# A change to a kernel

A Trainium2 kernel in raw Bass. Each change is traced through the code before it is run; then its result is given, and at the end why.

## The inputs

From the reference program:

~~~python
D_MODEL = 1024
BATCH = 1
SEQ = 512
DEPTH = 2
GRID_W = 64
CTX_LEN = 256
INNER = 2 * D_MODEL
NA_HEADS = 16
NA_DIM = D_MODEL // NA_HEADS
NA_WIDTH = NA_HEADS * NA_DIM
NA_WIN_H = 8
NA_WIN_W = 16
ML_HEADS = 4
ML_DIM = D_MODEL // ML_HEADS
ML_WIDTH = ML_HEADS * ML_DIM
ML_CHUNK = 64
HG_HEADS = 16
HG_KDIM = 128
HG_VDIM = INNER // HG_HEADS
HG_KW = HG_HEADS * HG_KDIM
HG_VW = HG_HEADS * HG_VDIM
HG_CHUNK = 32
ROPE_BASE = 10000.0
EPS = 1e-6
N_AB = (DEPTH + 1) // 2
N_C = DEPTH // 2
AB_SIZES = (NA_WIDTH,) * 4 + (ML_WIDTH,) * 5 + (4 * ML_HEADS,)
C_SIZES = (HG_KW, HG_KW, HG_KW, HG_VW, HG_VW)
AB_IN = sum(AB_SIZES)
C_IN = sum(C_SIZES)
F32 = jnp.float32
DEPTH_2 = 1
CONV_WIDTH = 512
CONV_K = 3
N_HEADS = 8
HEAD_DIM = 64
ATTN_WIDTH = N_HEADS * HEAD_DIM
Q_BLOCK = 128
N_GROUPS = 4
EXPERTS_PER_GROUP = 8
N_EXPERTS = N_GROUPS * EXPERTS_PER_GROUP
TOP_K_IN_GROUP = 2
D_EXPERT = 256
IN_COLS = 3 * CONV_WIDTH + 3 * ATTN_WIDTH + N_HEADS + 2 * D_MODEL
def setup_inputs(seed=0):
    out = dict(first_inputs(seed))
    for name, value in second_inputs(seed + 1).items():
        if name != "x":
            out[name + "_2"] = value
    return out
def setup_inputs(seed=0):
    import zlib
    import numpy as np
    out = dict(_drawn_inputs(seed))
    spreads = {}
    factors = {'q_norm_a': 8.0,
     'k_norm_a': 8.0,
     'rpb_a': 25.435,
     'h_norm_b': 6.044,
     'lb_c': 4.504,
     'h_norm_c': 4.923,
     'norm1_w_2': 5.942,
     'b_forget_2': 37.48,
     'q_norm_w_2': 64.0,
     'k_norm_w_2': 64.0,
     'norm2_w_2': 28.477,
     'b_router_group_2': 59.367,
     'b_router_expert_2': 64.0}
    for name, (base, spread) in spreads.items():
        noise = np.random.default_rng([zlib.crc32(name.encode()), seed]).standard_normal(out[name].shape)
        drawn = base * np.exp(spread * noise) if base else spread * noise
        out[name] = jnp.asarray(drawn.astype(out[name].dtype))
    for name, factor in factors.items():
        out[name] = (out[name] * factor).astype(out[name].dtype)
    return out
~~~

## The kernel

This version passes the check below. Parts that the changes do not touch are left out, as marked.

~~~python
from contextlib import ExitStack
from itertools import islice
import numpy as np
import concourse.bass as bass
from concourse import mybir
F32 = mybir.dt.float32
I32 = mybir.dt.int32
U32 = mybir.dt.uint32
ALU = mybir.AluOpType
ACT = mybir.ActivationFunctionType
AX_X = mybir.AxisListType.X
P = 128
D = 1024
KD = D // P
SEQ, CTX = 512, 256
LT, CT = SEQ // P, CTX // P
NT = LT + CT
NTOK = SEQ + CTX
EPS = 1e-6
NEG = -1e30
GRID_W, GRID_H = 64, SEQ // 64
# ... lines 22 to 27 left out
UK = 3 * COLS
ML_HEADS, ML_DIM = 4, 256
# ... lines 30 to 61 left out
    def ps(self, name, shape=(P, 512)):
        return self.stack.enter_context(self.nc.psum_tensor(f"{self.name}_{name}", list(shape), F32))
    def sem(self, name):
        self.sems.append(self.nc.alloc_semaphore(f"{self.name}_{name}"))
        return self.sems[-1]
def first_head(k, yT):
    flat = k["xs"][:, :, :].rearrange("p t d -> p (t d)")
    room = yT[:, :, :].rearrange("p c n -> p (c n)")[:, 8 * NTOK:8 * NTOK + KD * 2 * ML_DIM]
# ... lines 70 to 82 left out
HALF_TOK = NTOK // 2
GLA_TILE = (0, 1, 3, 4, 2, 5)
def spare_columns(k, n0, n):
    return k["yT"][:, n0:n0 + n, SEQ:NTOK]
# ... lines 87 to 93 left out
def stage_attention_a(nc, a, k, yT):
    HD = 64
    HALF, NEAR = P // 2, 2 * P
    KINDS = {0: (0, [(2, 6)]), 1: (NEAR, [(2, 5), (1, 2)]), 2: (NEAR, [(2, 5), (1, 2)]), 3: (2 * NEAR, [(0, 4)])}
    ORDER = [*range(LT, NT), *range(LT)]
    OPENING = (0, 0)
# ... lines 100 to 103 left out
    with Stage(nc, "na") as s:
# ... lines 105 to 115 left out
        u_rev, bias = s.sb("u_rev", [P, 2, GRID_H, UK]), s.sb("bias", [P, 2, 3 * NEAR])
# ... lines 117 to 119 left out
        m_near, m_ctx, nm, sums, rinv = (s.sb(n, [P, NT, 2]) for n in ("m_near", "m_ctx", "nm", "sums", "rinv"))
# ... lines 121 to 125 left out
        NCH, CG, GATE = 512, 32, 2 * KD
# ... lines 127 to 132 left out
        room = sc[:, :, :].rearrange("p h c -> p (h c)")
# ... lines 134 to 139 left out
        w_in = [s.sem(f"w_in{u}") for u in range(2)]
# ... lines 141 to 623 left out
def stage_mlstm(nc, a, k, yT):
    DH, KB = ML_DIM, ML_DIM // P
    NU = NT
    HEADS = range(ML_HEADS)
    SECTIONS = ((4, 5), (6,), (7, 8))
    LEAD = [(c, j) for c in range(2) for j in range(NT)]
    OPENING = [(0, 0, j) for j in range(NT)] + [(0, 2, 0)]
    SPLIT = (1, 1, 2, 1, 2, 2, 3)
    ADA = [(ML_HEADS - 1, 3, b) for b in range(6)]
    NCH, CG = 512, 32
# ... lines 634 to 642 left out
    with Stage(nc, "ml") as s:
# ... lines 644 to 648 left out
        ab = [s.sb(f"ab{d}", [P, NTOK]) for d in range(2)]
# ... lines 650 to 664 left out
        g, t0, t1 = flat[:, 0:NTOK], flat[:, NTOK:2 * NTOK], v_room[:, 0:NTOK]
# ... lines 666 to 675 left out
        proj, turn, o_ps = [s.ps(f"proj{u}") for u in range(2)], s.ps("turn"), s.ps("o")
# ... lines 677 to 681 left out
        w_in = [s.sem(f"w_in{c}") for c in range(3)]
# ... lines 683 to 689 left out
        (zeroed, gates_ready, g_ready, ln_ready, a_ready, bm_ready, em_ready, rows_ready, rows_turned, cols_ready) = (
            s.sem(n) for n in ("zeroed", "gates_ready", "g_ready", "ln_ready", "a_ready", "bm_ready", "em_ready",
                               "rows_ready", "rows_turned", "cols_ready"))
# ... lines 693 to 706 left out
        order = OPENING + [g for i in HEADS for n in range(NU + 1) for g in following(i, n)]
# ... lines 708 to 710 left out
        with nc.Block() as block:
# ... lines 712 to 897 left out
            def _(act):
# ... lines 899 to 932 left out
                def decays(i, n):
# ... lines 934 to 938 left out
                    for d, ranges in enumerate(([fwd_range(n)], bwd_ranges(n))):
                        bias = k["m_cols"][:, n, d, i:i + 1]
# ... lines 941 to 959 left out
                def store_y(i, t):
                    act.wait_ge(y_turned, i * NU + t + 1)
                    tok = (t - CT) * P if t >= CT else SEQ + t * P
                    for b in range(KB):
                        row = ROW["h_norm_b"] + i * KB + b
                        act.activation(yT[:, KD + i * KB + b, tok:tok + P], turn[:, b * P:(b + 1) * P], ACT.Copy,
                                       scale=k["vecT"][:, row:row + 1])
# ... lines 967 to 981 left out
                for i in HEADS:
                    for n in range(NU + 1):
                        left = iter(following(i, n))
# ... lines 985 to 1046 left out
            def _(dve):
# ... lines 1048 to 1178 left out
                for i in HEADS:
                    for n in range(NU + 1):
                        left = iter(following(i, n))
# ... lines 1182 to 1203 left out
def stage_gla(nc, a, k, yT):
# ... lines 1205 to 1209 left out
    OPENING = (0, 0)
    with Stage(nc, "gla") as s:
# ... lines 1212 to 1222 left out
        qq, kk = [s.sb(f"qq{n}", [P, 2, SEQ]) for n in range(2)], [s.sb(f"kk{n}", [P, 2, SEQ]) for n in range(2)]
# ... lines 1224 to 1233 left out
        bank = [s.ps(f"bank{n}") for n in range(8)]
        lev, o_ps, t_ps = bank[0:2], bank[2], bank[3]
        f_ps, q_ps = [bank[n][:, 0:HALF_TOK] for n in (4, 5, 7)], bank[6]
        izc_ps, iz_ps = bank[4], (bank[5], bank[6])
        KH = KD // 2
        early, late = slice(0, HALF_TOK), slice(HALF_TOK, NTOK)
        h11, h12, h21, h22 = (k["hT"][:, c0:c0 + KH, to] for c0 in (0, KH) for to in (early, late))
        t1, t2, t3, t4 = (k["xs"][:, :, :].rearrange("p t d -> p (t d)")[:, n * KH * HALF_TOK:(n + 1) * KH * HALF_TOK]
                          .rearrange("p (c n) -> p c n", c=KH) for n in range(4))
        w11, w21, w12, w22 = (wf[:, c0:c0 + KH, x, :] for c0 in (0, KH) for x in range(2))
        sums = [spare_columns(k, 8 + 2 * n, 2).rearrange("p s (t c) -> p s t c", t=2) for n in range(4)]
        s1, s2, s3, s4 = ((lambda c, x=x: x[:, c // 2, c % 2, :]) for x in sums)
        lat = k["hT"][:, :, :].rearrange("p k (s n) -> p k s n", s=2)[:, :, :, 0:SEQ // 2]
        M1, M6, M2, M5, M7, M3, M4 = range(7)
        PRODUCTS = {M1: (0, lambda c: w11[:, c, :], h11), M6: (1, s2, t2), M2: (0, lambda c: w12[:, c, :], h21),
                    M5: (2, s1, t1), M7: (1, s3, t3), M3: (2, s4, h22), M4: (1, lambda c: w22[:, c, :], t4)}
        OPENS = (M1, M6, M5)
# ... lines 1251 to 1256 left out
        m1_stored, sums_ready, turned_in, u2_ready, u3_ready, c22_ready, c12_ready, c21_ready = (s.sem(n) for n in (
# ... lines 1258 to 1283 left out
        with nc.Block() as block:
# ... lines 1285 to 1322 left out
            def _(pe):
                def project_f(h, m):
# ... lines 1325 to 1337 left out
                    b, left, right = PRODUCTS[m]
                    for c in range(KH):
                        mm = pe.matmul(f_ps[b], left(c), right[:, c, :], start=m in OPENS and c == 0, stop=c == KH - 1,
                                       skip_group_check=m not in OPENS)
# ... lines 1342 to 1358 left out
                def project_iz(h, t):
# ... lines 1360 to 1363 left out
                    to, tok = slice(t % 2 * 2 * P, t % 2 * 2 * P + 2 * P), GLA_TILE[t]
# ... lines 1365 to 1384 left out
                def turn(h, last=False):
                    x = h[1]
                    p = following(h)
                    def level(n):
# ... lines 1389 to 1395 left out
                        for t in range(LT):
                            to = slice(t * P, (t + 1) * P)
# ... lines 1398 to 1466 left out
                    for t in range(LT):
                        to = slice(t * P, (t + 1) * P)
# ... lines 1469 to 1482 left out
            def _(act):
# ... lines 1484 to 1540 left out
                def take_iz(h, n):
                    act.wait_ge(iz_ready, at(h, 2, n + 1))
                    ps = iz_ps[n][:, :].rearrange("p (t x c) -> p t x c", t=2, x=2)
# ... lines 1544 to 1558 left out
                def turn(h, last=False):
# ... lines 1560 to 1601 left out
                    act.activation(yT[:, bass.ds(h[0] * 2 + h[1], 1), 0:SEQ].squeeze(1), t_ps[:, :], ACT.Copy,
                                   scale=hn[:, 0:1]).then_inc(yT_stored, 1)
# ... lines 1604 to 1632 left out
            def _(dve):
# ... lines 1634 to 1666 left out
                def store_f(h, g):
                    x = h[1] % 2
                    dve.wait_ge(sig_ready, at(h, 2, min(g, 1) + 1))
                    if g == 2:
                        to, u = f_ctx[:, :, :].rearrange("p d (s n) -> p (d s) n", s=2), u_f[:, :, SEQ // 2:HALF_TOK]
                    else:
                        to = decay[x][:, 1 - g, 0:SEQ].rearrange("p (s n) -> p s n", s=2)
                        u = u_f[:, 2 * g:2 * g + 2, 0:SEQ // 2]
                    dve.tensor_scalar(to, u, lbh[:, 1:2], lbh[:, 0:1], ALU.mult, ALU.add).then_inc(f_stored, 1)
# ... lines 1676 to 1709 left out
                def extend(h, z, n, first, step, done):
                    x = h[1] % 2
                    w, off, nb = LEVELS[n - 1], OFF[n - 1], SEQ // LEVELS[n - 1]
                    to = active(z[x], w, 0, SEQ)
                    by = bass.AP(decay[x][:, :, :].tensor, off + first, [[2 * PYR, P], [2, nb // 2], [step, 2], [0, w]])
                    dve.tensor_tensor(to, to, by, ALU.mult).then_inc(done, 1)
# ... lines 1716 to 1737 left out
                def turn(h, last=False):
# ... lines 1739 to 1772 left out
                    for n in range(3):
# ... lines 1774 to 1776 left out
                        for d in range(2):
                            t, to, m = (n, n + 1, n) if d == 0 else (3 - n, 2 - n, 2 - n)
                            up = dve.scalar_tensor_tensor(
                                out=st[:, d, to, :], in0=st[:, d, t, :], scalar=decay[x][:, 1 - d, OFF[NW] + t:OFF[NW] + t + 1],
                                in1=(t_ps, lev[0])[d][:, m * P:(m + 1) * P], op0=ALU.mult, op1=ALU.add)
                    up.then_inc(states_ready, 1)
# ... lines 1783 to 1794 left out
                    for t in range(LT):
                        up = dve.scalar_tensor_tensor(out=y[:, t, :], in0=o_ps[:, t * P:(t + 1) * P], scalar=rstd[:, t:t + 1],
                                                      in1=zs[x][:, t, :], op0=ALU.mult, op1=ALU.mult)
                    up.then_inc(y_ready, 1)
# ... lines 1799 to 1802 left out
def stage_router(nc, a, k, o):
# ... lines 1804 to 1806 left out
    with Stage(nc, "router") as s:
# ... lines 1808 to 1815 left out
        both, place, far = s.sb("both", [P, LT + 1, NE]), s.sb("place", [P, LT, NE]), s.sb("far", [P, LT, NE])
# ... lines 1817 to 1827 left out
        diff_ready, exp_ready, group_ready, group_exp = (
            s.sem(n) for n in ("diff_ready", "exp_ready", "group_ready", "group_exp"))
        iota_p, pair_first, code_of = o.table[:, 0:128], o.table[:, 128:128 + PAIRS + 1], o.table[:, 153:153 + NC]
        e64, block_ids, own_p = o.table[:, 161:161 + NE], o.table[:, 193:193 + NO], o.table[:, 209:210]
        with nc.Block() as block:
# ... lines 1833 to 1845 left out
            def _(act):
                act.wait_ge(group_ready, 1)
                act.activation(ex_g[:, :, :], ex_g[:, :, :], ACT.Exp).then_inc(group_exp, 1)
                act.wait_ge(diff_ready, 1)
                act.activation(ex[:, :], dv[:, :], ACT.Exp).then_inc(exp_ready, 1)
            @block.vector
            def _(dve):
# ... lines 1853 to 1870 left out
                dve.tensor_tensor(ex_g[:, :, :], lg[:, :, :], bc(mg, NG), ALU.subtract).then_inc(group_ready, 1)
# ... lines 1872 to 1887 left out
                dve.tensor_tensor(dv[:, :], v2[:, :], v1[:, :], ALU.subtract).then_inc(diff_ready, 1)
# ... lines 1889 to 1899 left out
                dve.wait_ge(exp_ready, 1)
# ... lines 1901 to 1970 left out
        s.iota, s.before, s.table = s.sb("iota", [P, 8]), s.sb("before", [P, P]), s.sb("table", [P, 210])
# ... lines 1972 to 1982 left out
def stage_experts(nc, a, k, o, weights):
    FC = DE // P
    KH = KD // 2
    order = pair_order()
    with Stage(nc, "moe") as s:
# ... lines 1988 to 2004 left out
        with nc.Block() as block:
# ... lines 2006 to 2056 left out
            def _(pe):
# ... lines 2058 to 2074 left out
                def down(n):
# ... lines 2076 to 2078 left out
                    else:
                        pe.wait_ge(weights.spare_d_in, 32 * (order[n] - MAIN + 1))
# ... lines 2081 to 2091 left out
                for n in range(PAIRS):
# ... lines 2093 to 2097 left out
                    else:
                        pe.wait_ge(weights.spare_gu_in, 64 * (order[n] - MAIN + 1))
# ... lines 2100 to 2115 left out
            def _(act):
                def store_h(n):
# ... lines 2118 to 2120 left out
                    act.activation(h[n % 2][:, 0:512], x_ps[0][:, :], ACT.Copy).then_inc(h_act, 1)
# ... lines 2122 to 2174 left out
PAIRS = MAIN + SPARE
NO_CODE = 4096
def pair_order():
    order, m, o = [], 0, 0
# ... lines 2179 to 2217 left out
def stage_local(nc, a, k, yaT, ybT, spare, f_rows):
    HD, PAIRS, CH = 64, 4, 512 // P
    OFF = [0, 1, 3, 6]
    PACK = 10 * P
    COLUMN = {"x": 0, "b": 512, "c": 1024}
# ... lines 2223 to 2225 left out
    with Stage(nc, "loc") as s:
# ... lines 2227 to 2236 left out
        bias = [s.sb(f"bias{u}", [P, 2, PACK]) for u in range(2)]
        p, pT = s.sb("p", [P, 2, SEQ]), s.sb("pT", [P, 2, SEQ])
        m, nm, sums, rinv = (s.sb(n, [P, PAIRS * LT, 2]) for n in ("m", "nm", "sums", "rinv"))
        flat = spare.rearrange("p c n -> p (c n)")
        g, t0, t1, cum, ones = (flat[0:8, n * SEQ:(n + 1) * SEQ] for n in range(5))
        c, s0, s1 = (flat[:, n * SEQ:(n + 1) * SEQ] for n in (5, 6, 4))
# ... lines 2243 to 2245 left out
        qk_ps, o_ps = s.ps("qk_ps"), s.ps("o_ps")
        w_in, wc_in = [s.sem(f"w_in{x}") for x in range(2)], [s.sem(f"wc_in{x}") for x in range(3)]
        home_in, const_in, f_saved = s.sem("home_in"), s.sem("const_in"), s.sem("f_saved")
        fb_in = [s.sem(f"fb_in{x}") for x in range(2)]
        (f_ready, g_ready, ln_ready, f_rows_ready, proj_ready, qkv_taken, c_taken, x_taken, y_done, squares_ready,
         means_ready, rstd_ready, qk_normed, qk_turned, qk_stored, consts_ready, bias_ready, scores_ready, max_ready,
         exp_ready, p_ready, pT_ready, pT_stored_dve, pT_stored_act, o_ready, o_stored) = (s.sem(n) for n in (
# ... lines 2253 to 2263 left out
        order = lead + [run for step in beside.values() for run in step]
# ... lines 2265 to 2268 left out
        with nc.Block() as block:
            @block.sync
            def _(sp):
                src = a["w_in_2"][0].rearrange("(k p) n -> p k n", p=P)
                def load_pair(i):
                    if i >= 2:
                        sp.wait_ge(proj_ready, place["qkv", i - 2, LT - 1] + 1)
                    for x in range(3):
                        c0 = 1536 + x * 512 + i * P
                        sp.dma_start(w[i % 2][:, :, x, :], src[:, :, c0:c0 + P]).then_inc(w_in[i % 2], 16)
                def load_conv(n):
# ... lines 2280 to 2282 left out
                    c0 = COLUMN[x] + chunk * P
                    sp.dma_start(wc[n % 3][:, :, :], src[:, :, c0:c0 + P]).then_inc(wc_in[n % 3], 16)
# ... lines 2285 to 2320 left out
            def _(pe):
# ... lines 2322 to 2339 left out
                def project(run):
                    kind, i, j = run
                    n = place[run]
                    if n >= 2:
                        wait_taken(order[n - 2])
                    if kind == "qkv":
                        if j == 0:
                            pe.wait_ge(w_in[i % 2], 48 * (i // 2 + 1))
# ... lines 2348 to 2406 left out
            def _(act):
                def store_qk(i, j):
                    to = slice(j * P, (j + 1) * P)
                    act.wait_ge(qk_turned, i * LT + j + 1)
                    act.activation(qT[i % 2][:, to], qk_ps[:, 0:P], ACT.Copy, scale=qw[:, 0:1])
                    act.activation(kT[i % 2][:, to], qk_ps[:, P:2 * P], ACT.Copy, scale=kw[:, 0:1]).then_inc(qk_stored, 1)
                def take(run):
                    kind, i, j = run
                    n = place[run]
                    if kind == "qkv":
                        dst = qkv[i % 2][:, j, :]
                        act.wait_ge(proj_ready, n + 1)
                        act.activation(dst, proj[n % 2][:, 0:3 * P], ACT.Copy).then_inc(qkv_taken, 1)
# ... lines 2420 to 2424 left out
                    elif j == "c":
# ... lines 2426 to 2428 left out
                        act.activation(c, proj[n % 2][:, :], ACT.Copy).then_inc(c_taken, 1)
                    if is_qkv(n - 1):
                        store_qk(*order[n - 1][1:])
                def exps(i, t):
# ... lines 2433 to 2437 left out
                    ex.then_inc(exp_ready, 1)
                def store_pT(i, t):
                    act.wait_ge(pT_ready, i * LT + t + 1)
                    act.activation(pT[:, 0, 0:n_keys(t)], pT_ps[0][:, 0:n_keys(t)], ACT.Copy).then_inc(pT_stored_act, 1)
# ... lines 2442 to 2446 left out
                act.activation(t0, t1, ACT.Ln, bias=1.0).then_inc(ln_ready, 1)
# ... lines 2448 to 2480 left out
            def _(dve):
# ... lines 2482 to 2495 left out
                def take(run):
                    kind, i, j = run
                    ps = proj[place[run] % 2]
                    if kind == "qkv":
                        normalise(i, j)
                    elif j == "x":
                        dve.wait_ge(proj_ready, place[run] + 1)
                        dve.wait_ge(c_taken, i + 1)
                        dve.tensor_tensor(u[:, 2:SEQ + 2], ps[:, :], c, ALU.mult).then_inc(x_taken, 1)
# ... lines 2505 to 2510 left out
                    elif j == "b":
                        dve.wait_ge(proj_ready, place[run] + 1)
                        dve.drain()
                        dve.tensor_tensor(yaT[:, i, 0:SEQ], s0, ps[:, :], ALU.mult).then_inc(y_done, 1)
# ... lines 2515 to 2525 left out
                def scale(i, t):
                    x = i * LT + t
                    dve.wait_ge(exp_ready, x + 1)
                    dve.reciprocal(rinv[:, x, :], sums[:, x, :])
                    dve.drain()
                    for h in range(2):
                        up = dve.tensor_scalar(p[:, h, 0:n_keys(t)], p[:, h, 0:n_keys(t)], rinv[:, x, h:h + 1], None, ALU.mult)
                    up.then_inc(p_ready, 1)
# ... lines 2534 to 2536 left out
                def store_o(i, t):
                    dve.wait_ge(o_ready, i * LT + t + 1)
                    dve.tensor_copy(ybT[:, i, t * P:(t + 1) * P], o_ps[:, 0:P]).then_inc(o_stored, 1)
# ... lines 2540 to 2542 left out
                dve.tensor_scalar(g, o_ps[0:8, :], bf, None, ALU.add).then_inc(g_ready, 1)
# ... lines 2544 to 2565 left out
def stage_output_norm(nc, a, k, name, lhs, w_dram, chunks, tiles, gates, norms, home, ahead, hosted=None, reload=(),
                      places=tuple(range(NT)), keep=None):
    NCH, CG = 512, 32
    KH, NJ = KD // 2, len(tiles)
    PIECES = [2, 3, *range(4, chunks + 1, 2)]
# ... lines 2571 to 2577 left out
    with Stage(nc, name) as s:
# ... lines 2579 to 2584 left out
        o_ps = [[s.ps(f"o{u}{h}") for h in range(2)] for u in range(2)]
        tr_ps, ada_ps, cols = [s.ps(f"tr{h}") for h in range(2)], s.ps("ada"), s.ps("cols")
        w_in = {c: s.sem(f"w_in{c}") for c in PIECES[:-1]}
# ... lines 2588 to 2595 left out
        with nc.Block() as block:
            @block.sync
            def _(sp):
                src = w_dram.rearrange("(k p) n -> p k n", p=P)
                for c0, c1 in zip(PIECES, PIECES[1:]):
                    sp.dma_start(w[:, c0 - 2:c1 - 2, :], src[:, c0:c1, :]).then_inc(w_in[c0], 16)
                for n, g in enumerate(gates):
# ... lines 2603 to 2605 left out
                for n, b in enumerate(blocks):
                    ada, c0 = a["w_ada_2"][0].rearrange("(k p) n -> p k n", p=P), (b - 12) * NCH
                    for q in range(2):
# ... lines 2609 to 2611 left out
                        sp.dma_start(aw[m % 3][:, :, :], ada[:, q * KH:(q + 1) * KH, c0:c0 + NCH]).then_inc(aw_in[m % 3], 16)
# ... lines 2613 to 2618 left out
            def _(pe):
                def product(x, h, c):
                    src = home(c, h) if c < 2 else w[:, c - 2, h * 512:(h + 1) * 512]
                    return pe.matmul(o_ps[x % 2][h][:, :], lhs(c, tiles[x]), src, start=c == 0, stop=c == chunks - 1)
                def turn_xn(x):
# ... lines 2624 to 2627 left out
                    for b in range(KD):
                        tr = pe.transpose(tr_ps[b // KH][:, b % KH * P:(b % KH + 1) * P], t[x % 2][:, b * P:(b + 1) * P],
# ... lines 2630 to 2638 left out
                def modulations(n):
# ... lines 2640 to 2643 left out
                    for q in range(2):
                        m = 2 * n + q
                        pe.wait_ge(aw_in[m % 3], 16 * (m // 3 + 1))
                        for g in range(KH):
                            mm = pe.matmul(ada_ps[g * CG:(g + 1) * CG, :], lhs_c[:, q * KH + g, :], aw[m % 3][:, g, :],
# ... lines 2649 to 2654 left out
                for c in range(2, chunks):
                    if c in w_in:
                        pe.wait_ge(w_in[c], 16)
                    for h in range(2):
                        mm = product(0, h, c)
                        if c == chunks - 1:
                            mm.then_inc(products_ready, 1)
                for x in range(1, NJ):
                    for h in range(2):
                        if x >= 2:
                            pe.wait_ge(taken, 2 * (x - 2) + h + 1)
                        for c in range(chunks):
                            if (x, h, c) in hosted:
                                modulations(slots.index((x, h, c)))
# ... lines 2669 to 2673 left out
                        mm.then_inc(products_ready, 1)
# ... lines 2675 to 2680 left out
            def _(act):
# ... lines 2682 to 2686 left out
                def scale(x):
                    act.wait_ge(rstd_ready, x + 1)
                    act.activation(t[x % 2][:, :], k["xs"][:, tiles[x], :], ACT.Copy, scale=rstd[:, x:x + 1]).then_inc(xn_ready, 1)
# ... lines 2690 to 2693 left out
                def modulate(x):
                    g, to = group_of(norms, tiles[x]), slice(places[tiles[x]] * P, (places[tiles[x]] + 1) * P)
                    mod, v = norms[g][3:]
                    act.wait_ge(gain_ready, 1)
                    for b in range(KH, KD):
                        src = tr_ps[1][:, (b - KH) * P:(b - KH + 1) * P]
                        ev = act.activation(k["hT"][:, b, to], src, ACT.Identity, scale=gain[:, g, b:b + 1],
                                            bias=k["modT"][:, mod + b:mod + b + 1, v])
# ... lines 2702 to 2705 left out
                def store_row(n):
# ... lines 2707 to 2709 left out
                    act.activation(row[:, :], ada_ps[:, :], ACT.Copy).then_inc(row_ready, 1)
# ... lines 2711 to 2713 left out
                scale(0)
                for x in range(1, NJ):
# ... lines 2716 to 2722 left out
                    scale(x)
# ... lines 2724 to 2734 left out
            def _(dve):
                def add(x, h):
                    g, at = group_of([r[1:] for r in gates], tiles[x]), slice(h * 512, (h + 1) * 512)
                    dve.wait_ge(products_ready, 2 * x + h + 1)
# ... lines 2739 to 2744 left out
                    dve.tensor_tensor(t[x % 2][:, at], o_ps[x % 2][h][:, :], gate[:, g, at], ALU.mult).then_inc(taken, 1)
# ... lines 2746 to 2753 left out
                def make_gain():
                    dve.drain()
                    for g, (_, _, nw, mod, v) in enumerate(norms):
                        dve.tensor_scalar(gain[:, g, :], k["modT"][:, mod + 8:mod + 16, v], 1.0, None, ALU.add)
                    dve.drain()
                    for g, (_, _, nw, mod, v) in enumerate(norms):
                        dve.tensor_tensor(gain[:, g, :], gain[:, g, :], k["vecT"][:, nw:nw + 8], ALU.mult)
                    dve.drain().then_inc(gain_ready, 1)
                def modulate(x):
                    g, to = group_of(norms, tiles[x]), slice(places[tiles[x]] * P, (places[tiles[x]] + 1) * P)
                    mod, v = norms[g][3:]
                    for b in range(KH):
                        src = tr_ps[0][:, b * P:(b + 1) * P]
                        ev = dve.tensor_scalar(k["hT"][:, b, to], src, gain[:, g, b:b + 1],
# ... lines 2768 to 2803 left out
def stage_start(nc, a, k):
    NCH, CG, NB = 512, 32, 4
    KH = KD // 2
    ORDER = (1, 0)
    nw, mod = ROW["norm_w"], MOD_L0
    with Stage(nc, "start") as s:
# ... lines 2810 to 2819 left out
        tr_ps = [[s.ps(f"tr{n}{h}") for h in range(2)] for n in range(2)]
        ada_ps, cols, vps = [s.ps(f"ada{n}") for n in range(2)], s.ps("cols"), s.ps("vps")
        small_in, const_in, rpb_in = s.sem("small_in"), s.sem("const_in"), s.sem("rpb_in")
        x_in, w_in = [s.sem(f"x_in{n}") for n in range(3)], [s.sem(f"w_in{n}") for n in range(NB)]
        pair_in = s.sem("pair_in")
        (zeroed, vectors_turned, vectors_ready, exp_ready, padded, lbx_ready, lbe_ready, lhs_ready, ada_ready, row_ready,
         row_turned, mods_stored, gain_ready, squares_ready, means_ready, rstd_ready, xn_ready, turned, stored_act,
         stored_dve) = (s.sem(n) for n in (
             "zeroed", "vectors_turned", "vectors_ready", "exp_ready", "padded", "lbx_ready", "lbe_ready", "lhs_ready",
             "ada_ready", "row_ready", "row_turned", "mods_stored", "gain_ready", "squares_ready", "means_ready",
             "rstd_ready", "xn_ready", "turned", "stored_act", "stored_dve"))
        with nc.Block() as block:
            @block.sync
            def _(sp):
# ... lines 2834 to 2838 left out
                for n in range(NB):
                    b = 2 * ORDER[n // 2] + n % 2
                    sp.dma_start(w[n // 2][:, :, n % 2 * NCH:(n % 2 + 1) * NCH], src[:, :, b * NCH:(b + 1) * NCH])\
                        .then_inc(w_in[n], 16)
# ... lines 2843 to 2855 left out
            def _(pe):
                def turn_xn(t):
# ... lines 2858 to 2861 left out
                    for b in range(KD):
                        tr = pe.transpose(tr_ps[t % 2][b // KH][:, b % KH * P:(b % KH + 1) * P], xn[t % 2][:, b * P:(b + 1) * P],
                                          k["ident"][:, :])
                    tr.then_inc(turned, 1)
                def products(n):
                    pe.wait_ge(w_in[n], 16)
# ... lines 2868 to 2892 left out
            def _(act):
# ... lines 2894 to 2905 left out
                def store(t):
                    act.wait_ge(turned, t + 1)
                    act.activation(k["hT"][:, KH:KD, t * P:(t + 1) * P], tr_ps[t % 2][1][:, :].rearrange("p (b c) -> p b c", b=KH),
                                   ACT.Copy).then_inc(stored_act, 1)
                def store_row(n):
# ... lines 2911 to 2913 left out
                    act.activation(row[n % 2][:, :], ada_ps[n % 2][:, :], ACT.Copy).then_inc(row_ready, 1)
# ... lines 2915 to 2917 left out
                act.activation(e[:, :], k["vecT"][:, 0:24], ACT.Exp, scale=-1.0).then_inc(exp_ready, 1)
# ... lines 2919 to 2922 left out
                act.activation(lb_t[:, 0:2, :], lb_t[:, 0:2, :], ACT.Exp).then_inc(lbe_ready, 1)
# ... lines 2924 to 2927 left out
                for n in range(NB):
# ... lines 2929 to 2936 left out
                    for b in range(4 * (n - 2) + 2, 4 * (n - 2) + 4):
                        act.activation(k["hT"][:, b, 0:SEQ], k["hT"][:, b, 0:SEQ], ACT.Identity, scale=gain[:, 0, b:b + 1],
                                       bias=k["modT"][:, mod + b:mod + b + 1, 0])
                act.wait_ge(padded, 16)
            @block.vector
            def _(dve):
# ... lines 2943 to 2945 left out
                def scale(t):
# ... lines 2947 to 2950 left out
                def store(t):
                    dve.wait_ge(turned, t + 1)
                    dve.tensor_copy(k["hT"][:, 0:KH, t * P:(t + 1) * P], tr_ps[t % 2][0][:, :].rearrange("p (b c) -> p b c", b=KH))\
# ... lines 2954 to 2971 left out
                scale(0)
                dve.wait_ge(exp_ready, 1)
                dve.tensor_scalar(u[:, :], e[:, :], 1.0, None, ALU.add)
                scale(1)
                dve.drain()
                dve.reciprocal(e[:, :], u[:, :])
# ... lines 2978 to 2983 left out
                for t in range(2, NT):
                    mean(t)
                    store(t - 2)
                    scale(t)
# ... lines 2988 to 2990 left out
                dve.tensor_tensor(lb_t[:, 0, :], lb[:, 0:16], lb_t[:, 2, :], ALU.subtract)
                dve.tensor_tensor(lb_t[:, 1, :], lb[:, 16:32], lb_t[:, 2, :], ALU.subtract)
# ... lines 2993 to 2998 left out
                dve.reciprocal(lb_t[:, 0, :], lb_t[:, 2, :])
# ... lines 3000 to 3003 left out
                for n in range(NB):
# ... lines 3005 to 3018 left out
                    for b, g in ((b0, 0), (b0 + 1, 0), (b0, 1), (b0 + 1, 1), (b0 + 2, 1), (b0 + 3, 1)):
                        to = (slice(0, SEQ), slice(SEQ, NTOK))[g]
                        dve.tensor_scalar(k["hT"][:, b, to], k["hT"][:, b, to], gain[:, g, b:b + 1],
                                          k["modT"][:, mod + b:mod + b + 1, g], ALU.mult, ALU.add)
def stage_merge_out(nc, a, k, yaT, ybT, mergedT, o):
    KH, KQ = KD // 2, 4
    NL = 4 + NE
    with Stage(nc, "mo") as s:
# ... lines 3027 to 3043 stand in the diff
            @block.sync
            def _(sp):
                src = a["w_in_2"][0].rearrange("(k p) n -> p k n", p=P)
# ... lines 3047 to 3053 stand in the diff
                    for x in range(2):
                        sp.dma_start(wo[n % 2][:, x, :, :], outs[x][:, :, n * P:(n + 1) * P]).then_inc(w_in[n % 2], 16)
                load(1)
                sp.dma_start(w2[:, :, :], a["w_o_2"][0].rearrange("(k p) n -> p k n", p=P)).then_inc(w2_in, 16)
                for n, r in enumerate((GATE1_B2, GAIN2_B2, SHIFT2_B2, GATE2_B2)):
                    sp.dma_start(row[n][:, :] if n < 3 else row[n], k["mod_rows"][r:r + 1, :].to_broadcast([P, D]))\
                        .then_inc(rows_in, 16)
                for src_r, c0, n in (("w_router_group_2", 0, 4), ("w_router_expert_2", 4, NE)):
                    sp.dma_start(o.w_route[:, :, c0:c0 + n], a[src_r][0].rearrange("(k p) n -> p k n", p=P))\
                        .then_inc(o.tables_in, 16)
                for src_r, c0, n in (("b_router_group_2", 0, 4), ("b_router_expert_2", 4, NE)):
                    sp.dma_start(o.b_route[:, c0:c0 + n], a[src_r].to_broadcast([P, n])).then_inc(o.tables_in, 16)
# ... lines 3066 to 3070 left out
                sp.wait_ge(merged, KD)
                o.load_gu(sp, 1, 1)
                o.load_d(sp, 1, 1)
                sp.wait_ge(products_ready, 2 * LT)
# ... lines 3075 to 3077 left out
            def _(pe):
                def product(x, h, c):
                    return pe.matmul(o_ps[x % 2][h][:, :], mergedT[:, c, x * P:(x + 1) * P], w2[:, c, h * 512:(h + 1) * 512],
                                     start=c == 0, stop=c == KD - 1)
                def turn_h(x):
# ... lines 3083 to 3085 left out
                        pe.wait_ge(stored_dve, x)
                    for b in range(KD):
                        tr = pe.transpose(tr_ps[b // KH][:, b % KH * P:(b % KH + 1) * P], t[x % 2][:, b * P:(b + 1) * P],
                                          k["ident"][:, :])
                    tr.then_inc(turned, 1)
                def logits(x):
                    pe.wait_ge(stored_act, x + 1)
                    pe.wait_ge(stored_dve, x + 1)
                    for kk in range(KD):
# ... lines 3095 to 3116 stand in the diff
                    if c == KD - 1:
                        pe.wait_ge(merged, KD)
                    for h in range(2):
                        mm = product(0, h, c)
                        if c == KD - 1:
                            mm.then_inc(products_ready, 1)
                pe.wait_ge(o.tables_in, 16 * 7)
                for x in range(1, LT):
                    for h in range(2):
                        if x >= 2:
                            pe.wait_ge(taken, 2 * (x - 2) + h + 1)
                        for c in range(KD):
                            mm = product(x, h, c)
                        mm.then_inc(products_ready, 1)
# ... lines 3131 to 3136 left out
            def _(act):
                def square(x, h):
                    act.wait_ge(added, 2 * x + h + 1)
                    act.activation(t[x % 2][:, h * 512:(h + 1) * 512], k["xs"][:, x, h * 512:(h + 1) * 512], ACT.Square,
                                   accum_out=ss[:, x, h:h + 1])
                    act.drain().then_inc(squares_ready, 1)
                def store(x):
                    act.wait_ge(h_ready, x + 1)
                    act.dma_start(k["xn_rows"][x * P:(x + 1) * P, :], t[x % 2][:, :]).then_inc(rows_saved, 16)
                    act.wait_ge(turned, x + 1)
# ... lines 3147 to 3157 stand in the diff
                        if h == 0 and x >= 1:
                            store(x - 1)
                store(LT - 1)
                act.wait_ge(rows_saved, 16 * LT)
# ... lines 3162 to 3173 stand in the diff
                    if x >= 2 and h == 0:
                        dve.wait_ge(turned, x - 1)
                        dve.wait_ge(rows_saved, 16 * (x - 1))
                    dve.tensor_tensor(t[x % 2][:, at], o_ps[x % 2][h][:, :], row[0][:, at], ALU.mult).then_inc(taken, 1)
                    dve.drain()
                    dve.tensor_tensor(k["xs"][:, x, at], k["xs"][:, x, at], t[x % 2][:, at], ALU.add).then_inc(added, 1)
                def rows(x):
                    dve.wait_ge(squares_ready, 2 * x + 2)
                    dve.tensor_tensor(ms[:, x:x + 1], ss[:, x, 0:1], ss[:, x, 1:2], ALU.add)
# ... lines 3183 to 3187 left out
                    dve.drain()
                    dve.tensor_tensor(t[x % 2][:, :], t[x % 2][:, :], row[2][:, :], ALU.add).then_inc(h_ready, 1)
                def store(x):
                    dve.wait_ge(turned, x + 1)
                    dve.tensor_copy(k["hT"][:, KH:KD, x * P:(x + 1) * P], tr_ps[1][:, :].rearrange("p (b c) -> p b c", b=KH))\
                        .then_inc(stored_dve, 1)
                def take_logits(x):
                    dve.wait_ge(logits_ready, x + 1)
# ... lines 3196 to 3210 stand in the diff
                dve.wait_ge(rows_in, 16 * 4)
                for x in range(LT):
                    for h in range(2):
                        add(x, h)
                        if h == 0 and x >= 1:
                            store(x - 1)
                    rows(x)
                    if x >= 1:
# ... lines 3219 to 3221 left out
def stages(nc, a, k):
    y_tile = lambda c, j: k["yT"][:, c, j * P:(j + 1) * P]
    wide = lambda name, c0, n: a[name][0].rearrange("(k p) n -> p k n", p=P)[:, :, c0:c0 + n]
# ... lines 3225 to 3247 left out
def constants():
# ... lines 3249 to 3257 left out
    for t, halves in ((0, (2, 3, 4, 5)), (1, (2, 3, 4, 1)), (3, (0, 1, 2, 3))):
        m = np.zeros((2, GRID_H, half, len(halves), GRID_H, half), f)
        for ci in range(COLS):
            q = COLS * t + ci
            for n, x in enumerate(halves):
# ... lines 3263 to 3286 left out
def program(nc, a):
    with ExitStack() as ctx:
        def sb(name, shape, dt=F32):
            return ctx.enter_context(nc.sbuf_tensor(name, shape, dt))
        k = {"xs": sb("xs", [P, NT, D]), "hT": sb("hT", [P, KD, NTOK]), "ident": sb("ident", [P, P]),
# ... lines 3292 to 3303 left out
        order = stages(nc, a, k)
        for stage in order[0:2]:
            stage()
        with nc.sbuf_tensor("home", [P, 2 * D], F32) as k["home"]:
            for stage in order[2:5]:
                stage()
        for stage in order[5:]:
# ... lines 3311 to 3330 left out
~~~

## The check

Each version is built for the chip and then run in the instruction-level simulator with its race detector on. The run must end, and the outputs must be finite and agree with the reference within bounds. A version can fail by a data race, a semaphore race, a deadlock, NaN or inf, wrong values, a read of memory that it has not written, or a refusal by the build. The simulator fills memory that was never written with NaN and refuses most reads of bytes that still belong to an earlier tile. The race detector takes semaphore waits and drains, with what follows from them, as order. Queue order serves between TensorE's matmuls and transposes, except in the row-tile case below; on another engine it does not order a compute instruction's write after an earlier compute instruction's read, whatever the distance. It also counts as data races, when nothing orders them, two engines on one PSUM bank and 32-partition quadrant, reads included; two matmuls from different row tiles of one tiling mode into one bank and quadrant; and two Pool instructions in which different Q7 cores both read or both write the same 16 partitions, the cores being counted from each operand's start partition. A wait on an engine's compute instruction covers its earlier compute instructions. Most reads of SBUF or PSUM bytes last written under another tensor's name are refused, padding included.

## Change 1, to the kernel above

~~~diff
--- before.py
+++ after.py
@@ -3027,17 +3027,34 @@
         room = o.second
         wg, wo = ([x, y] for x, y in zip(merge_home(k), (room[:, 0:2048].rearrange("p (x k c) -> p x k c", x=2, k=KD),
                                                          room[:, 2048:3072].rearrange("p (x k c) -> p x k c", x=2, k=KQ))))
-        e, r, m = (room[:, n * 1024:(n + 1) * 1024].rearrange("p (x c) -> p x c", x=2) for n in (6, 7, 8))
+        NH = SEQ // 2
+        e = [room[:, c0:c0 + 1024].rearrange("p (x c) -> p x c", x=4) for c0 in (6144, 11264)]
+        m = room[:, 8192:9216].rearrange("p (x c) -> p x c", x=2)
+        sums = [[room[:, c0 + x * 512:c0 + (x + 1) * 512].rearrange("p (k c) -> p k c", k=KH) for x in range(4)]
+                for c0 in (3072, 9216)]
+        h11, h12, h21, h22 = (k["hT"][:, c0:c0 + KH, to * NH:(to + 1) * NH] for c0 in (0, KH) for to in range(2))
+        t1, t2, t3, t4 = (spare_columns(k, 4 * n, 4) for n in range(4))
+        M1, M2, M3, M4, M5, M6, M7 = range(7)
+        FIRST = (M1, "a", M2, "b", M6, M5, M7, M3, M4)
+        REST = (M1, M6, M2, M5, "a", M7, "b", M3, M4)
+        OPENS = (M1, M6, M5)
+        def order(n):
+            return FIRST if n == 0 else REST
+        def made(n, m):
+            return 7 * n + [x for x in order(n) if x not in ("a", "b")].index(m) + 1
         w2, t = s.sb("w2", [P, KD, D]), [s.sb(f"t{u}", [P, D]) for u in range(2)]
         row = [s.sb("gate_row", [P, D]), s.sb("gain_row", [P, D]), s.sb("shift_row", [P, D]), o.gate]
         ss, ms, rstd, half = s.sb("ss", [P, LT, 2]), s.sb("ms", [P, LT]), s.sb("rstd", [P, LT]), s.sb("half", [P, 1])
         ps = [[s.ps(f"{n}{u}") for n in ("gc", "ga", "pa", "pb")] for u in range(2)]
+        acc = [(ps[u][0][:, 0:NH], ps[u][1][:, 0:NH], ps[u][0][:, NH:SEQ]) for u in range(2)]
         o_ps, tr_ps, lg_ps = [ps[0][0:2], ps[0][2:4]], ps[1][0:2], ps[1][2]
         w_in, w2_in, rows_in = [s.sem(f"w_in{n}") for n in range(2)], s.sem("w2_in"), s.sem("rows_in")
-        (gates_ready, pairs_ready, exp_ready, e_read, merged, products_ready, taken,
+        m1_stored, sums_ready, turned_in, u2_ready, u3_ready, c22_ready, c12_ready, c21_ready = (s.sem(n) for n in (
+            "m1_stored", "sums_ready", "turned_in", "u2_ready", "u3_ready", "c22_ready", "c12_ready", "c21_ready"))
+        (gates_ready, pairs_ready, sig_ready, e_read, merged, products_ready, taken,
          added, squares_ready, means_ready, rstd_ready, h_ready, turned, stored_act, stored_dve, logits_ready,
          rows_saved) = (s.sem(n) for n in (
-             "gates_ready", "pairs_ready", "exp_ready", "e_read", "merged",
+             "gates_ready", "pairs_ready", "sig_ready", "e_read", "merged",
              "products_ready", "taken", "added", "squares_ready", "means_ready", "rstd_ready", "h_ready", "turned",
              "stored_act", "stored_dve", "logits_ready", "rows_saved"))
         with nc.Block() as block:
@@ -3047,7 +3064,8 @@
                 outs = [a[n][0].rearrange("(k p) n -> p k n", p=P) for n in ("w_out_conv_2", "w_out_attn_2")]
                 def load(n):
                     if n >= 2:
-                        sp.wait_ge(pairs_ready, n - 1)
+                        sp.wait_ge(gates_ready, 7 * (n - 1))
+                        sp.wait_ge(pairs_ready, 2 * (n - 1))
                     for x in range(2):
                         sp.dma_start(wg[n % 2][:, x, :, :], src[:, :, 3080 + x * D + n * P:3080 + x * D + (n + 1) * P])\
                             .then_inc(w_in[n % 2], 16)
@@ -3095,22 +3113,43 @@
                         mm = pe.matmul(lg_ps[:, x * 64:x * 64 + NL], k["hT"][:, kk, x * P:(x + 1) * P], o.w_route[:, kk, :],
                                        start=kk == 0, stop=kk == KD - 1)
                     mm.then_inc(logits_ready, 1)
+                def gate_product(n, m):
+                    u = n % 2
+                    s1, s2, s3, s4 = sums[u]
+                    bank, left, right = {M1: (0, wg[u][:, 0, 0:KH, :], h11), M2: (0, wg[u][:, 0, KH:KD, :], h21),
+                                         M6: (1, s2, t2), M5: (2, s1, t1), M7: (1, s3, t3), M3: (2, s4, h22),
+                                         M4: (1, wg[u][:, 1, KH:KD, :], t4)}[m]
+                    if m == M2:
+                        pe.wait_ge(m1_stored, n + 1)
+                    if m == M6:
+                        pe.wait_ge(turned_in, 1)
+                        pe.wait_ge(sums_ready, n + 1)
+                    if m == M7:
+                        pe.wait_ge(u2_ready, n + 1)
+                    if m == M3:
+                        pe.wait_ge(c22_ready, n + 1)
+                    if m == M4:
+                        pe.wait_ge(u3_ready, n + 1)
+                    for c in range(KH):
+                        mm = pe.matmul(acc[u][bank], left[:, c, :], right[:, c, :], start=m in OPENS and c == 0,
+                                       stop=c == KH - 1, skip_group_check=m not in OPENS)
+                    mm.then_inc(gates_ready, 1)
+                def pair_product(n, x):
+                    u, yy = n % 2, (yaT, ybT)[x]
+                    for kk in range(KQ):
+                        mm = pe.matmul(ps[u][2 + x][:, :], wo[u][:, x, kk, :], yy[:, kk, 0:SEQ], start=kk == 0,
+                                       stop=kk == KQ - 1)
+                    mm.then_inc(pairs_ready, 1)
                 for n in range(KD):
-                    u = n % 2
                     if n >= 1:
-                        pe.wait_ge(w_in[u], 64 * ((n + 1) // 2))
+                        pe.wait_ge(w_in[n % 2], 64 * ((n + 1) // 2))
                     if n >= 2:
                         pe.wait_ge(merged, n - 1)
-                    for x in range(2):
-                        for kk in range(KD):
-                            mm = pe.matmul(ps[u][x][:, :], wg[u][:, x, kk, :], k["hT"][:, kk, 0:SEQ], start=kk == 0,
-                                           stop=kk == KD - 1)
-                    mm.then_inc(gates_ready, 1)
-                    for x, yy in enumerate((yaT, ybT)):
-                        for kk in range(KQ):
-                            mm = pe.matmul(ps[u][2 + x][:, :], wo[u][:, x, kk, :], yy[:, kk, 0:SEQ], start=kk == 0,
-                                           stop=kk == KQ - 1)
-                    mm.then_inc(pairs_ready, 1)
+                    for m in order(n):
+                        if m in ("a", "b"):
+                            pair_product(n, "ab".index(m))
+                        else:
+                            gate_product(n, m)
                 pe.wait_ge(w2_in, 16)
                 pe.wait_ge(merged, KD - 1)
                 for c in range(KD):
@@ -3147,11 +3186,21 @@
                     act.activation(k["hT"][:, 0:KH, x * P:(x + 1) * P], tr_ps[0][:, :].rearrange("p (b c) -> p b c", b=KH),
                                    ACT.Copy).then_inc(stored_act, 1)
                 for n in range(KD):
-                    act.wait_ge(gates_ready, n + 1)
-                    if n >= 1:
-                        act.wait_ge(e_read, n)
-                    act.activation(e[:, 0, :], ps[n % 2][0][:, :], ACT.Exp, scale=-1.0)
-                    act.activation(e[:, 1, :], ps[n % 2][1][:, :], ACT.Exp, scale=-1.0).then_inc(exp_ready, 1)
+                    g = e[n % 2]
+                    act.wait_ge(gates_ready, made(n, M1))
+                    if n >= 2:
+                        act.wait_ge(e_read, n - 1)
+                    act.activation(g[:, 2, :], acc[n % 2][0], ACT.Copy).then_inc(m1_stored, 1)
+                    act.wait_ge(gates_ready, made(n, M2))
+                    act.activation(g[:, 0, :], acc[n % 2][0], ACT.Exp, scale=-1.0)
+                    act.wait_ge(c12_ready, n + 1)
+                    act.wait_ge(c22_ready, n + 1)
+                    act.wait_ge(c21_ready, n + 1)
+                    act.activation(g[:, 1:4, :], g[:, 1:4, :], ACT.Exp, scale=-1.0)
+                    act.drain()
+                    act.activation(g[:, :, :], g[:, :, :], ACT.Ln, bias=1.0)
+                    act.drain()
+                    act.activation(g[:, :, :], g[:, :, :], ACT.Exp, scale=-1.0).then_inc(sig_ready, 1)
                 for x in range(LT):
                     for h in range(2):
                         square(x, h)
@@ -3162,12 +3211,39 @@
             @block.gpsimd
             def _(pool):
                 pool.memset(half[:, :], -0.5)
-                pool.drain()
+                for n in range(KD):
+                    u = n % 2
+                    s1, s2, s3, s4 = sums[u]
+                    w11, w12, w21, w22 = (wg[u][:, x, c0:c0 + KH, :] for x in range(2) for c0 in (0, KH))
+                    if n >= 1:
+                        pool.wait_ge(w_in[u], 64 * ((n + 1) // 2))
+                    if n >= 2:
+                        pool.wait_ge(gates_ready, 7 * (n - 1))
+                    pool.tensor_tensor(s1, w21, w22, ALU.add)
+                    pool.tensor_tensor(s3, w11, w21, ALU.subtract)
+                    pool.drain()
+                    pool.tensor_tensor(s2, s1, w11, ALU.subtract)
+                    pool.drain()
+                    pool.tensor_tensor(s4, w12, s2, ALU.subtract)
+                    pool.drain().then_inc(sums_ready, 1)
                 for x in range(LT):
                     pool.wait_ge(means_ready, x + 1)
                     pool.tensor_tensor(rstd[:, x:x + 1], ms[:, x:x + 1], half[:, :], ALU.pow).then_inc(rstd_ready, 1)
             @block.vector
             def _(dve):
+                def gate_sums(n):
+                    g, (_, b, c) = e[n % 2], acc[n % 2]
+                    dve.wait_ge(m1_stored, n + 1)
+                    dve.wait_ge(gates_ready, made(n, M6))
+                    dve.tensor_tensor(g[:, 1, :], b, g[:, 2, :], ALU.add).then_inc(u2_ready, 1)
+                    dve.wait_ge(gates_ready, made(n, M7))
+                    dve.tensor_tensor(g[:, 3, :], b, g[:, 2, :], ALU.add).then_inc(u3_ready, 1)
+                    dve.drain()
+                    dve.tensor_tensor(g[:, 3, :], c, g[:, 3, :], ALU.add).then_inc(c22_ready, 1)
+                    dve.wait_ge(gates_ready, made(n, M3))
+                    dve.tensor_tensor(g[:, 1, :], c, g[:, 1, :], ALU.add).then_inc(c12_ready, 1)
+                    dve.wait_ge(gates_ready, made(n, M4))
+                    dve.tensor_tensor(g[:, 2, :], b, g[:, 2, :], ALU.add).then_inc(c21_ready, 1)
                 def add(x, h):
                     at = slice(h * 512, (h + 1) * 512)
                     dve.wait_ge(products_ready, 2 * x + h + 1)
@@ -3196,15 +3272,21 @@
                     dve.tensor_tensor(o.lg[:, x, :], lg_ps[:, x * 64:x * 64 + 4], o.b_route[:, 0:4], ALU.add)
                     dve.tensor_tensor(o.le[:, x, :, :].rearrange("p g e -> p (g e)"), lg_ps[:, x * 64 + 4:x * 64 + NL],
                                       o.b_route[:, 4:NL], ALU.add)
+                dve.tensor_tensor(t1, h12, h11, ALU.subtract)
+                dve.drain()
+                dve.tensor_tensor(t2, h22, t1, ALU.subtract)
+                dve.tensor_tensor(t3, h22, h12, ALU.subtract)
+                dve.drain()
+                dve.tensor_tensor(t4, h21, t2, ALU.subtract)
+                dve.drain().then_inc(turned_in, 1)
                 for n in range(KD):
-                    dve.wait_ge(exp_ready, n + 1)
-                    dve.tensor_scalar(r, e, 1.0, None, ALU.add).then_inc(e_read, 1)
-                    dve.drain()
-                    dve.reciprocal(r, r)
-                    dve.drain()
-                    dve.wait_ge(pairs_ready, n + 1)
+                    gate_sums(n)
+                    dve.wait_ge(sig_ready, n + 1)
+                    dve.wait_ge(pairs_ready, 2 * n + 2)
                     for x in range(2):
-                        dve.tensor_tensor(m[:, x, :], ps[n % 2][2 + x][:, :], r[:, x, :], ALU.mult)
+                        up = dve.tensor_tensor(m[:, x, :], ps[n % 2][2 + x][:, :],
+                                               e[n % 2][:, 2 * x:2 * x + 2, :].rearrange("p s c -> p (s c)"), ALU.mult)
+                    up.then_inc(e_read, 1)
                     dve.drain()
                     dve.tensor_tensor(mergedT[:, n, 0:SEQ], m[:, 0, :], m[:, 1, :], ALU.add).then_inc(merged, 1)
                 dve.wait_ge(o.tables_in, 16 * 7)
~~~

### Trace

1. Hunks in order.
- H1: `e` becomes two [P,4,256] views of `room` (6144, 11264); `r` goes; `sums` at 3072 and 9216; `t1..t4` from `spare_columns`; orders `FIRST`, `REST`; `acc[u]` = `ps[u][0][:, 0:256]`, `ps[u][1][:, 0:256]`, `ps[u][0][:, 256:512]`; eight new semaphores.
- H2: `load(n)` waits on `gates_ready` 7(n-1) and `pairs_ready` 2(n-1).
- H3: TensorE runs seven `gate_product` groups and two `pair_product` groups per n.
- H4: ScalarE copies `acc[..][0]` to `g[:, 2, :]`, reads it again through Exp, then Exp, Ln, Exp.
- H5: Pool forms `s1..s4` per n; the drain after the memset goes.
- H5 also: VectorE `gate_sums(n)`.
- H6: VectorE forms `t1..t4`; the merge multiplies by `e[n % 2]`.

2. Space in `room`, in columns: `wg` 0..2047, `wo` 2048..3071, `sums[0]` 3072..5119, `e[0]` 6144..7167, `m` 8192..9215, `sums[1]` 9216..11263, `e[1]` 11264..12287. These are disjoint. The width of `o.second` and the ranges `load_gu` and `load_d` write are left out. `t1..t4` cover `yT[:, 0:16, 512:768]`, each [P,4,256], matching `h11`. What else lives there in this stage is left out.

3. Banks. `s.ps` allocates [128, 512] fp32, 2 KiB per partition, which is one bank. `acc[u][0]` and `acc[u][2]` are therefore two halves of the single bank `ps[u][0]`, on all four quadrants. In `stage_gla` the three accumulators are `bank[4]`, `bank[5]`, `bank[7]`, three separate banks; here two share one. Writers of `ps[u][0]` in the loop over n: M1, M2 (low half), M5, M3 (high half).

4. Counts. For n = 0 the products run M1, M2, M6, M5, M7, M3, M4, so `made(0, ·)` = 1, 2, 3, 4, 5, 6, 7 in that order. For n = 1, `REST` gives M1 8, M6 9, M2 10, M5 11, M7 12, M3 13, M4 14. For n = 7 the base is 49 and the last value is 56.

5. Is ScalarE's copy of M1 ordered against TensorE's next write to that bank? The copy follows `act.wait_ge(gates_ready, made(n, M1))` and increments `m1_stored`. M2 begins with `pe.wait_ge(m1_stored, n + 1)`, and M5 and M3 come after M2 in both orders. That wait closes it.

6. Is ScalarE's second read ordered against M5? The lines are `act.wait_ge(gates_ready, made(n, M2))` and `act.activation(g[:, 0, :], acc[n % 2][0], ACT.Exp, scale=-1.0)`, with no increment attached. The read comes after M2.
- n = 0: after M2, TensorE runs "b" (no wait), then M6, waiting on `turned_in` 1 and `sums_ready` 1, then M5 with no wait of its own. `turned_in` comes from VectorE before its loop, `sums_ready` from Pool. Neither follows from ScalarE's Exp. The last ScalarE event TensorE has seen is `m1_stored` = 1, from the earlier copy.
- n = 1: M5 directly follows M2 with no wait. `gates_ready` reaches 10, ScalarE starts reading columns 0..255 of `ps[1][0]`, and TensorE starts writing columns 256..511 of the same bank.
- n = 7: the same with value 52 and bank `ps[1][0]`.
The Trainium skill, PSUM — Partial Sum Buffer, states that two engines on one bank and quadrant collide even on disjoint columns. The check counts this as a data race. No wait orders the pair on any trip.

7. A second pair on that bank. VectorE reads `c` in `dve.tensor_tensor(g[:, 3, :], c, g[:, 3, :], ALU.add)`. Before it VectorE has waited on `m1_stored` n+1 and `gates_ready` `made(n, M7)`. ScalarE's Exp read of the low half is issued after the `m1_stored` copy and signals nothing until `sig_ready`, which VectorE waits for only after `gate_sums`. Two readers on `ps[u][0]` are unordered, and reads count. M3 waits on `c22_ready`, which likewise does not follow from the Exp.

8. Written-bits in the shared bank. M1 opens with `start`, clearing the bank's bits and setting columns 0..255. M2 has no `start` and comes before M5 in both orders, so it adds: low half = M1 + M2. M5's `start` clears bits only, and the low half keeps its data. M3 adds onto M5's columns. Bank 1 runs M6 (`start`), M7, M4. The order preserves every sum.

9. Values. With a = w11, b = w12, c = w21, d = w22: s1 = c+d, s3 = a−c, s2 = c+d−a, s4 = b−s2; t1 = h12−h11, t2 = h22−t1, t3 = h22−h12, t4 = h21−t2.
- `g[1]` = M1+M6+M5+M3. M1+M6+M5 = a·h12 + s2·h22, and M3 adds (b−s2)·h22, giving a·h12 + b·h22, gate 0 on the late tokens.
- `g[3]` = M1+M6+M7+M5 = c·h12 + (s2+s3)·h22 + (a − s3 − c)·h12 = c·h12 + d·h22, gate 1 late.
- `g[2]` = M1+M6+M7+M4, where M1+M6+M7 = c·h11 + d·t2 and M4 = d·(h21−t2), giving c·h11 + d·h21.
exp(−ln(1+exp(−x))) is the sigmoid. The layout `g[2x:2x+2]` gives early then late tokens. The algebra agrees.

10. Bank 1. M7 waits on `u2_ready`, after VectorE's first read of `b`; M4 waits on `u3_ready`, after the second. VectorE's third read follows `made(n, M4)`. Reuse at n+2 follows `merged` n−1, which follows `sig_ready`. All are ordered.

11. Deadlock, n = 1. VectorE enters `gate_sums(1)` after `merged` 1, which needs only trip 0. M2 needs the copy, which needs value 8. M7 needs `u2_ready` (value 9), M3 needs `c22_ready` (12), M4 needs `u3_ready` (12). Each producer precedes its consumer, so there is no cycle. Pool at n = 2 needs `gates_ready` 7 and `w_in[0]` 64, the constant TensorE already uses.

12. Same-engine neighbours. On VectorE the last instruction of `gate_sums` writes `g[:, 2, :]` after the `u3_ready` instruction read it. A drain follows that read, and the `u2_ready` read lies before the same drain. `g[:, 1, :]` is rewritten after the drain too. On ScalarE, `g[0]` is written before the first drain and read after it. Each VectorE instruction takes at most one PSUM input. Pool's operands are all SBUF, and `half` is covered by the drains in the loop.

13. Weight reuse. `load(2)` waits on `gates_ready` 7 and `pairs_ready` 2. Pool's reads of `wg[0]` end in `sums_ready` 1, which M6 waited for, so they precede value 7. Pool's rewrite of `sums[0]` waits for the same value. Both close. For n = 0 the arrival of `wg[0]` is decided in lines left out. Pool's back-to-back `s1` and `s3` read the same partitions from the same cores.

14. Weighing. Values, written-bits and semaphore counts hold, and no cycle appears. The unordered pair of step 6, ScalarE's Exp read of `ps[u][0][:, 0:256]` against M5's write to `ps[u][0][:, 256:512]`, lacks an order on every schedule and arises at n = 0. The pair of step 7 follows on the same bank. The forecast is a data race by PSUM bank conflict.

Verdict before the run: it fails with a data race (chance of passing: 4 in 100).

### Result

The version failed with a data race.

~~~text
PsumBankConflict: PSUM bank conflict (core 0): Activation READ(mo_gc0) and the earlier PE WRITE(mo_gc0) both use PSUM bank 0, partitions 0-31, and nothing orders them: the earlier instruction is PE instruction #6147 and engine Activation is only synchronized with PE instructions through #6137.
Prior Instruction I-17915 :  PE Matmult out=[dt.float32@mo_gc0_set+256:[[512, 128], [1, 256]]] in=[dt.float32@yT_set+1280:[[12288, 128], [1, 256]], dt.float32@routes_weights1_set+3200:[[12288, 128], [1, 128]]] start_tensor_calc=False stop_tensor_calc=False tile_size=(128, 128) tile_position=(0, 0) 
Current Instruction I-18399 : ACT Activation wait:S[mo_gates_ready]>=2 out=[dt.float32@routes_weights1_set+6144:[[12288, 128], [1, 256]]] in=[dt.float32@mo_gc0_set:[[512, 128], [1, 256]], 0, -1, 0] func=ActivationFunctionType.Exp 
~~~

## Trying a fix

Step 6 found this fault at n = 0: the Exp waiting on `mo_gates_ready` >= 2 is ordered through PE #6137, M2's last matmul. PE #6147, ten matmuls later (four "b", four M6, two M5), is M5's second. M5 needs a wait on that Exp, which also closes step 7.

~~~diff
--- before.py
+++ after.py
@@ -3049,4 +3049,5 @@
         acc = [(ps[u][0][:, 0:NH], ps[u][1][:, 0:NH], ps[u][0][:, NH:SEQ]) for u in range(2)]
         o_ps, tr_ps, lg_ps = [ps[0][0:2], ps[0][2:4]], ps[1][0:2], ps[1][2]
+        c11_read = s.sem("c11_read")
         w_in, w2_in, rows_in = [s.sem(f"w_in{n}") for n in range(2)], s.sem("w2_in"), s.sem("rows_in")
         m1_stored, sums_ready, turned_in, u2_ready, u3_ready, c22_ready, c12_ready, c21_ready = (s.sem(n) for n in (
@@ -3127,4 +3128,6 @@
                     if m == M7:
                         pe.wait_ge(u2_ready, n + 1)
+                    if m == M5:
+                        pe.wait_ge(c11_read, n + 1)
                     if m == M3:
                         pe.wait_ge(c22_ready, n + 1)
@@ -3193,5 +3196,5 @@
                     act.activation(g[:, 2, :], acc[n % 2][0], ACT.Copy).then_inc(m1_stored, 1)
                     act.wait_ge(gates_ready, made(n, M2))
-                    act.activation(g[:, 0, :], acc[n % 2][0], ACT.Exp, scale=-1.0)
+                    act.activation(g[:, 0, :], acc[n % 2][0], ACT.Exp, scale=-1.0).then_inc(c11_read, 1)
                     act.wait_ge(c12_ready, n + 1)
                     act.wait_ge(c22_ready, n + 1)
~~~

M5 now starts after the Exp read of the same trip. VectorE reads `c` only after M7, which follows M5 in both orders, so the reader pair closes too. Exp needs only M2, which precedes M5, so no cycle arises; the count is one per trip. One more semaphore is used. The main risk is a second fault in left-out lines: the arrival of `wg[0]` for Pool, or other uses of `room` and `yT`. Chance of passing: 83 in 100.

The patched version passed the check.

The pass confirms that the patched version orders every access the check met. It was not run on a chip. The patch cures the fault: M5, and what TensorE runs after it, now waits for the Exp of the same trip; all seven products stay. The forecast's "Exp needs only M2" is false: the Exp also follows the copy, with its `act.wait_ge(e_read, n - 1)`, and ScalarE's work of the trip before. None of those needs M5 of the same trip or a product after it, so no cycle arises. The risks about left-out lines were guesses.

## Why change 1 failed

The rule is in the Trainium skill, PSUM — Partial Sum Buffer: two engines on one bank and quadrant collide, even on disjoint columns. Before the change each gate product had a bank to itself. ScalarE read it only after `act.wait_ge(gates_ready, n + 1)`, when both gate groups of the trip were done. TensorE wrote the bank again two trips later, behind `merged`.

On a chip the harm comes where the accesses overlap: that page reports status 1004 and wrong data for colliding readers. Overlap is likely for n ≥ 1, where M5 directly follows M2 (not run).

The trace in hindsight. Step 6 decided it: it named the pair in the message. One index is false: step 10 lets reuse at n+2 follow `merged` n−1, but `pe.wait_ge(merged, n - 1)` on trip n+2 waits for n+1, which is what covers trip n; the step's conclusion holds. Step 7's pair, VectorE reading `c` beside the Exp, is not in the message, which shows one conflict. Step 2 left the width of `o.second` open; the message shows 12288 columns for the tensor that holds `e[0]` at 6144, which fits the highest column used, 12287. Steps 2 and 13 rested on left-out lines for the spare `yT` columns and the arrival of `wg[0]` at n = 0; the patched version keeps both uses and passes the check.

To carry over. When a change puts two accumulators into one PSUM bank, list every TensorE write and every ScalarE or VectorE read or write of that bank, and find an order, by a wait or by what follows from waits, for each cross-engine pair that shares a quadrant. Disjoint columns give no protection within a bank and quadrant.
